# A change to a kernel

A Trainium2 kernel in Tile. Each change is traced through the code before it is run; then its result is given, and at the end why.

## The inputs

From the reference program:

~~~python
D_MODEL = 1024
BATCH = 1
SEQ = 256
DEPTH = 2
CHUNK = 64
HEAD_DIM = 128
MIX_WIDTH = D_MODEL
RET_WIDTH = MIX_WIDTH // 2
SB_WIDTH = MIX_WIDTH - RET_WIDTH
N_RET_HEADS = RET_WIDTH // HEAD_DIM
N_SB_HEADS = SB_WIDTH // HEAD_DIM
D_FF = ((8 * D_MODEL // 3 + 255) // 256) * 256
SB_BLOCK = 128
ROPE_BASE = 10000.0
EPS = 1e-6
IN_WIDTHS = (RET_WIDTH, RET_WIDTH, RET_WIDTH, RET_WIDTH, SB_WIDTH, SB_WIDTH, SB_WIDTH)
IN_WIDTH = sum(IN_WIDTHS)
IN_SPLITS = tuple(int(c) for c in np.cumsum(IN_WIDTHS)[:-1])
GRID_W = 64
CTX_LEN = 256
N_MOD = 9
D_FF_2 = int(math.ceil(8 * D_MODEL / 3 / 128)) * 128
FFN_RES = 0.5
NEG_INF = -1e30
A_WIDTH = D_MODEL // 4
A_HEADS = 4
A_HEAD_DIM = A_WIDTH // A_HEADS
CHUNK_2 = 128
B_WIDTH = D_MODEL // 2
B_HEADS = 4
B_V_DIM = B_WIDTH // B_HEADS
B_QK_DIM = B_V_DIM // 2
C_WIDTH = D_MODEL // 4
C_HEAD_DIM = 64
C_HEADS = C_WIDTH // C_HEAD_DIM
C_KV_HEADS = 2
C_GROUP = C_HEADS // C_KV_HEADS
WINDOW = 128
BLK = 128
W_UV_A = 2 * A_WIDTH
def setup_inputs(seed=0):
    out = dict(first_inputs(seed))
    for name, value in second_inputs(seed + 1).items():
        if name != "x":
            out[name + "_2"] = value
    return out
def setup_inputs(seed=0):
    import zlib
    import numpy as np
    out = dict(_drawn_inputs(seed))
    spreads = {}
    factors = {'ret_norm_g': 5.776,
     'sb_norm_g': 3.325,
     'norm2_g': 3.087,
     'final_g': 2.813,
     'norm_pre_2': 4.546,
     'norm_post_2': 5.186,
     'gmlp_v_gain_2': 25.357,
     'gmlp_b_s_2': 73.425,
     'diff_subln_2': 200.0,
     'swa_sink_2': 8.0}
    for name, (base, spread) in spreads.items():
        noise = np.random.default_rng([zlib.crc32(name.encode()), seed]).standard_normal(out[name].shape)
        drawn = base * np.exp(spread * noise) if base else spread * noise
        out[name] = __import__('jax').numpy.asarray(drawn.astype(out[name].dtype))
    for name, factor in factors.items():
        out[name] = (out[name] * factor).astype(out[name].dtype)
    return out
~~~

## The kernel

This version passes the check below. Parts that the changes do not touch are left out, as marked.

~~~python
import math
from contextlib import ExitStack
import numpy as np
import concourse.bass as bass
import concourse.tile as tile
from concourse import mybir
from concourse._compat import with_exitstack
F32 = mybir.dt.float32
F32R = mybir.dt.float32r
I32 = mybir.dt.int32
AF = mybir.ActivationFunctionType
ALU = mybir.AluOpType
AX = mybir.AxisListType
PSUM = bass.MemoryType.PSUM
P = 128
D = 1024
S = 256
KT = D // P
DEPTH = 2
DFF = 2816
NJ = DFF // P
EPS = 1e-6
NMOD = 9
IN1 = 3584
GC = 256
GW = 1024
R_SLOTS = 5
RAW_SLOTS = 3
LOOK = 12000.0
DIST = 2
# ... lines 31 to 37 stand in the diff
N_BASE = 256
C_COS1 = 0
C_SIN1 = 256
N_ROPE1 = 512
C_TRI = 0
C_VALID = 128
C_NEG = 256
C_ONED = 384
N_SB1 = 512
C_COS2 = 0
C_SIN2 = 256
C_ROT2 = 512
C_BAND = 640
N_C2 = 1152
N_DEC = 4 * 384
TABLES = (("base", N_BASE), ("rope1", N_ROPE1), ("sb1", N_SB1), ("c2", N_C2), ("dec", N_DEC))
def const_tables():
    f = np.float32
    t = {n: np.zeros((P, w), f) for n, w in TABLES}
    base, rope1, sb1, c2, dec = (t[n] for n, _ in TABLES)
# ... lines 58 to 75 left out
    ang2 = np.concatenate([ar, ar, ac, ac], axis=1).T
    c2[:, C_COS2:C_COS2 + S] = np.tile(np.cos(ang2), (2, 1))
    c2[:, C_SIN2:C_SIN2 + S] = np.tile(np.sin(ang2), (2, 1))
    for m in range(P):
        if (m // 16) % 2 == 0:
            c2[m + 16, C_ROT2 + m] = -1.0
        else:
            c2[m - 16, C_ROT2 + m] = 1.0
    k = np.arange(S)[None, :]
    for b in range(2):
        q = b * P + i[:, None]
        c2[:, C_BAND + b * S:C_BAND + (b + 1) * S] = np.where(np.abs(q - k) <= 128, 0.0, -1e30)
# ... lines 88 to 101 left out
class Unit:
    def __init__(self, pe, fn, grans, deps, stream):
        self.pe, self.fn, self.grans, self.deps, self.stream = pe, fn, grans, deps, stream
        self.start = self.end = None
class Stream(list):
    __hash__ = object.__hash__
    def __init__(self, name, prio):
        super().__init__()
        self.name, self.prio = name, prio
    def add(self, pe, fn, grans=(), deps=()):
        u = Unit(pe, fn, tuple(grans), tuple(deps), self)
        for g in u.grans:
            g.left += 1
        self.append(u)
        return u
def plan(streams, r_slots):
    pos = {s: 0 for s in streams}
    t = 0.0
    order, grans = [], []
# ... lines 121 to 124 left out
    while any(pos[s] < len(s) for s in streams):
        best = None
        for s in streams:
# ... lines 128 to 132 left out
            for d, lat in u.deps:
# ... lines 134 to 136 left out
                start = max(start, d.end + lat)
# ... lines 138 to 141 left out
            for g in u.grans:
                if g.idx is None:
                    j = len(grans) + n_new - r_slots
# ... lines 145 to 159 left out
        assert best is not None, [(s.name, pos[s], len(s)) for s in streams]
        _, s, u, start = best
        pos[s] += 1
        for g in u.grans:
            if g.idx is None:
                g.idx = len(grans)
# ... lines 166 to 169 left out
                gready.append(avail)
                gfree.append(None)
                g.start = start
                left[g.idx] = g.left
                grans.append(g)
# ... lines 175 to 177 left out
        for g in u.grans:
# ... lines 179 to 181 left out
        order.append(u)
    return order, grans
@with_exitstack
def tile_two_blocks(ctx: ExitStack, tc, io, out):
    nc = tc.nc
    V, A, PE, G = nc.vector, nc.scalar, nc.tensor, nc.gpsimd
    ctx.enter_context(tc.manual_schedule())
    cpool = ctx.enter_context(tc.tile_pool(name="cpool", bufs=1))
    raw_p = ctx.enter_context(tc.tile_pool(name="raw_p", bufs=RAW_SLOTS))
    hl_p = ctx.enter_context(tc.tile_pool(name="hl_p", bufs=R_SLOTS))
    wk = ctx.enter_context(tc.tile_pool(name="wk", bufs=1))
    sm = ctx.enter_context(tc.tile_pool(name="sm", bufs=4))
    ps_mm = ctx.enter_context(tc.tile_pool(name="ps_mm", bufs=8, space=PSUM))
    cst = cpool.tile([P, N_BASE], F32, name="cst")
    ident = cst[:, C_ID:C_ID + 128]
    onec = cst[:, C_ONE:C_ONE + 128]
    dr = ctx.enter_context(tc.tile_pool(name="dr", bufs=1, space=bass.MemoryType.DRAM))
    res = [wk.tile([P, 2, D], F32, name=f"res{c}") for c in range(2)]
    X, H = 0, 1
    vecs = cpool.tile([P, 320], F32, name="vecs")
    V_N1, V_N2, V_FIN, V_RET, V_SB, V_SUB = 0, 16, 32, 40, 48, 56
    V_C, V_PRE, V_POST, V_BM = 58, 74, 122, 170
    sc = cpool.tile([P, 2, KT], F32, name="sc")
    modt = [cpool.tile([P, 2, 72], F32, name=f"modt{l}") for l in range(DEPTH)]
# ... lines 206 to 215 left out
    def t2k(shape, name):
        return wk.tile(shape, F32, tag="t2k", name=name, bufs=4)
    def t1k(shape, name):
        return wk.tile(shape, F32, tag="t1k", name=name, bufs=4)
    def at_ps(shape, name):
        return ps_mm.tile(shape, F32, tag="mm", name=name)
    def mm_ps(shape, name):
        return ps_mm.tile(shape, F32, tag="mm", name=name)
# ... lines 224 to 229 left out
    def mm3(ps, lh, ll, rh, rl, first, last):
        PE.matmul(ps, lh, rh, start=first, stop=False)
        PE.matmul(ps, lh, rl, start=False, stop=False)
        PE.matmul(ps, ll, rh, start=False, stop=last)
# ... lines 234 to 243 left out
    def rsqrt_small(v):
# ... lines 245 to 248 left out
        V.tensor_single_scalar(y.bitcast(I32), v.bitcast(I32), 1, op=ALU.logical_shift_right)
# ... lines 250 to 252 left out
        for _ in range(3):
# ... lines 254 to 264 left out
        V.tensor_scalar(v, ps, inv, EPS, op0=ALU.mult, op1=ALU.add)
        return rsqrt_small(v)
    def bcast(rb, y):
        for j in range(y.shape[1]):
            PE.matmul(rb[:, j * P:(j + 1) * P], y[:, j:j + 1].to_broadcast([P, P]), ident,
                      start=True, stop=True)
    def sq_piece(c, b, e, src):
        if b == 0 and e == 0:
            ssq[c] = sm.tile([P, 2, 2], F32, tag=f"ssq{c}", name="ssq", bufs=2)
# ... lines 274 to 276 left out
    def rstd_tok(c):
        v = sm.tile([P, 16], F32, tag="rs_v", name="rs_v")[:, :2]
        V.tensor_add(v, ssq[c][:, :, 0], ssq[c][:, :, 1])
        V.tensor_scalar(v, v, 1.0 / D, EPS, op0=ALU.mult, op1=ALU.add)
        return rsqrt_small(v)
    def pre_units(st, c, gain_of, shift_of, deps):
        box = {}
        def head():
            r = rstd_tok(c)
            z = wk.tile([P, 2, D], F32, tag=f"A{c}", name=f"z{c}")
# ... lines 287 to 291 left out
        def tr(i):
            def fn():
                if i == 0:
                    ytile[c] = wk.tile([P, 2, KT, S], F32R, tag=f"y{c}", name=f"y{c}")
                y, z = ytile[c], box["z"]
                ps = mm_ps([P, 2, S], "mm_y")
                for j in range(2):
                    k = 2 * i + j
                    for b in range(2):
                        PE.transpose(ps[:, j, b * P:(b + 1) * P], z[:, b, k * P:(k + 1) * P], ident)
                for j in range(2):
                    k = 2 * i + j
                    if shift_of is None:
                        A.activation(y[:, 0, k, :], ps[:, j, :], AF.Copy, scale=gain_of(k))
                        V.scalar_tensor_tensor(y[:, 1, k, :], ps[:, j, :], gain_of(k), y[:, 0, k, :],
                                               op0=ALU.mult, op1=ALU.subtract)
                    else:
                        A.activation(y[:, 0, k, :], ps[:, j, :], AF.Identity, bias=shift_of(k), scale=gain_of(k))
                        t = t1k([P, S], "t")
                        V.scalar_tensor_tensor(t, ps[:, j, :], gain_of(k), y[:, 0, k, :],
                                               op0=ALU.mult, op1=ALU.subtract)
                        V.tensor_scalar_add(y[:, 1, k, :], t, shift_of(k))
            return fn
        d = [(u, 3000.0)]
        for i in range(4):
            u = st.add(4 * MM, tr(i), deps=d)
# ... lines 318 to 320 left out
        def fn():
            r = rstd_tok(c)
            for b in range(2):
                for e in range(2):
                    t = t2k([P, 512], "t2")
                    V.scalar_tensor_tensor(t, fo[c][b][e], r[:, b:b + 1], ctab[c][:, e * 512:(e + 1) * 512],
                                           op0=ALU.mult, op1=ALU.mult)
                    V.tensor_add(rpiece(c, b, e), rpiece(c, b, e), t)
                    sq_piece(c, b, e, rpiece(c, b, e))
        return st.add(0, fn, deps=deps)
    def coef_unit(st, l, c, j):
        def fn():
            ctab[c] = wk.tile([P, D], F32, tag=f"coef{c}", name=f"coef{c}")
            r = (2 * j + c) * 8
            G.dma_start(ctab[c], coefd[l][r:r + 8, :].rearrange("k p -> (k p)").unsqueeze(0).to_broadcast([P, D]))
        st.add(0, fn, deps=[(mod_done[l, j], 3000.0)])
    def row_units(st, c, gp, src_of, first, last, mode, deps):
        u = None
        order = ((0, 0), (0, 1), (1, 0), (1, 1)) if last else ((0, 0), (1, 0), (0, 1), (1, 1))
        for n_, (b, e) in enumerate(order):
            def fn(b=b, e=e, n_=n_):
                if first and n_ == 0:
                    if mode == "sb":
                        t = wk.tile([P, 2, D], F32, tag=f"A{c}", name=f"fo{c}")
                        fo[c] = [[t[:, x, y * 512:(y + 1) * 512] for y in range(2)] for x in range(2)]
                    else:
                        fo[c] = [[None, None], [None, None]]
                if mode == "sb":
                    ps = mm_ps([P, 512], "mm_r")
                else:
                    if first:
                        fo[c][b][e] = mm_ps([P, 512], "mm_f")
                    ps = fo[c][b][e]
                op, cl = (True, True) if mode == "sb" else (first, last)
                for k in range(2):
                    xh, xl = (t[:, b * P:(b + 1) * P] for t in src_of(k))
                    mm3(ps, xh, xl, wsl(gp[e], 0, k, 0, 512), wsl(gp[e], 1, k, 0, 512),
                        op and k == 0, cl and k == 1)
                if mode == "sb":
                    if first:
                        A.copy(fo[c][b][e], ps)
                    else:
                        V.tensor_add(fo[c][b][e], fo[c][b][e], ps)
                elif mode == "res" and last:
                    V.tensor_add(rpiece(c, b, e), rpiece(c, b, e), ps)
                if last:
                    sq_piece(c, b, e, rpiece(c, b, e) if mode == "res" else fo[c][b][e])
            u = st.add(6 * MM5, fn, grans=[gp[e]], deps=deps if n_ == 0 else ())
        return u
    def ffn(st, c, gg, gu, gd, mode, dep, pace):
        abox = {}
        cols = {}
        def col(j):
            def fn():
                y = ytile[c]
                ps = mm_ps([P, 2, S], "mm_c")
                proj(ps[:, 0, :], gg[j], y)
                proj(ps[:, 1, :], gu[j], y)
                sg = t1k([P, S], "sg")
                A.activation(sg, ps[:, 0, :], AF.Silu)
                a = t1k([P, S], "a")
                V.tensor_mul(a, sg, ps[:, 1, :])
                if j == 0:
                    abox["t"] = wk.tile([P, 4, 2, S], F32R, tag=f"B{c}", name=f"a{c}")
                hl = abox["t"][:, j % 4]
                A.copy(hl[:, 0, :], a)
                V.tensor_sub(hl[:, 1, :], a, hl[:, 0, :])
                abox[j] = hl
            cols[j] = st.add(48 * MM, fn, grans=[gg[j], gu[j]], deps=[dep] if j == 0 else ())
            pace.append(cols[j])
# ... lines 391 to 395 left out
                             [(cols[2 * s + 1], 2200.0)])
        for j in range(NJ):
            col(j)
            if j >= 2 and j % 2 == 0:
                row(j // 2 - 1)
        return row(NJ // 2 - 1)
    def load_m(ap, n):
        return [Gran(ap[:, i * P:(i + 1) * P].rearrange("(k p) n -> p k n", p=P), "m") for i in range(n)]
    def load_k(ap, n):
        return [[Gran(ap[512 * e:512 * (e + 1), i * GC:(i + 1) * GC].rearrange("(k p) n -> p k n", p=P), "k")
                 for e in range(2)] for i in range(n)]
    def load_rows(ap, n):
        return [[Gran(ap[i * GC:(i + 1) * GC, 512 * e:512 * (e + 1)].rearrange("(k p) n -> p k n", p=P), "row")
                 for e in range(2)] for i in range(n)]
    def load_mix(ap, n, kcols):
        return [load_k(ap[:, i * GC:(i + 1) * GC], 1)[0] if i in kcols else load_m(ap[:, i * GC:(i + 1) * GC], 2)
                for i in range(n)]
    sx = Stream("x", 2)
# ... lines 414 to 419 stand in the diff
    def start0():
        nc.sync.dma_start(cst, io["tab_base"])
        for b in range(2):
            nc.sync.dma_start(res[X][:, b, :], io["x"][0, b * P:(b + 1) * P, :])
        for n, tag in (("rope1", "kc"), ("sb1", "vc"), ("dec", "B1")):
            T1[n] = wk.tile([P, dict(TABLES)[n]], F32, tag=tag, name="tab_" + n)
            G.dma_start(T1[n], io["tab_" + n])
        rows = t2k([P, 4, P], "rows")
        r0, r1, r2, r3 = (rows[:, i, :] for i in range(4))
        def ld(r, at, src, n):
            G.dma_start(r[at:at + n, :], src)
        ld(r0, V_N1, io["norm1_g"].rearrange("l (k p) -> (l k) p", p=P), 16)
        ld(r0, V_N2, io["norm2_g"].rearrange("l (k p) -> (l k) p", p=P), 16)
        ld(r0, V_FIN, io["final_g"].rearrange("(k p) -> k p", p=P), 8)
        ld(r0, V_RET, io["ret_norm_g"].rearrange("l (k p) -> (l k) p", p=P), 8)
        ld(r0, V_SB, io["sb_norm_g"].rearrange("l (k p) -> (l k) p", p=P), 8)
        ld(r0, V_SUB, io["diff_subln_2"], 2)
        ld(r0, V_C, io["c_2"].rearrange("o (k p) -> (o k) p", p=P), 8)
# ... lines 438 to 440 left out
        ld(r2, 0, io["b_mod_2"][0].rearrange("(k p) -> k p", p=P), 72)
        ld(r3, 0, io["b_mod_2"][1].rearrange("(k p) -> k p", p=P), 72)
        lp = t2k([P, DEPTH, 4, 64], "lp")
        G.dma_start(lp.rearrange("p l i d -> p (l i d)"),
                    io["diff_lambda_2"].rearrange("l i d -> (l i d)").unsqueeze(0).to_broadcast([P, DEPTH * 256]))
        G.dma_start(sinkt.rearrange("p l h -> p (l h)"),
                    io["swa_sink_2"].rearrange("l h -> (l h)").unsqueeze(0).to_broadcast([P, DEPTH * 4]))
        tok["rows"] = [r0, r1, r2, r3]
        tok["lp"] = lp
        nc.sync.dma_start(res[H], io["ctx_2"][0].rearrange("(b p) d -> p b d", p=P))
    def start1():
        for b in range(2):
            for e in range(2):
                sq_piece(X, b, e, rpiece(X, b, e))
        rows = tok["rows"]
        ps = at_ps([P, 512], "at_v")
        n = [(0, 74), (74, 96), (170, 72), (242, 72)]
        for r, (at, m) in zip(rows, n):
            PE.transpose(ps[:, at:at + m], r[:m, :], ident[:m, :m])
        A.copy(vecs[:, :314], ps[:, :314])
    def start2():
        A.activation(sc.rearrange("p c k -> p (c k)"), vecs[:, V_C:V_C + 16], AF.Silu)
# ... lines 463 to 465 left out
        sl = sm.tile([P, DEPTH, 2], F32, tag="sl", name="sl", bufs=1)
        V.tensor_reduce(sl, pr, axis=AX.X, op=ALU.add)
        el = sm.tile([P, DEPTH, 2], F32, tag="el", name="el", bufs=1)
        A.activation(el, sl, AF.Exp)
        for l in range(DEPTH):
# ... lines 471 to 473 left out
            V.tensor_scalar_mul(subg[:, l:l + 1], vecs[:, V_SUB + l:V_SUB + l + 1], 1.0 - li)
    sx.add(0, start0)
    u_s1 = sx.add(4 * MM, start1)
    u_s2 = sx.add(0, start2)
    mod_done = {}
    totals = {}
    def mod_units(l, lo, hi, pace, after, buffers):
        wm = io["w_mod_2"][l]
        M = {}
        g0, g1 = 8 * lo, 8 * hi
        def load(g):
            if g < g1:
                i, k = divmod(g, 8)
                G.dma_start(M["raw"][g % len(M["raw"])], wm[k * P:(k + 1) * P, i * D:(i + 1) * D])
        def part(g):
            i, k = divmod(g, 8)
            def fn():
                if g == g0:
                    M["raw"], M["acc"] = buffers()
                    for n in range(len(M["raw"])):
                        load(g + n)
# ... lines 495 to 517 stand in the diff
                cf = sm.tile([P, 2, KT], F32, tag="cf", name="cf", bufs=1)
                pre = vecs[:, V_PRE + (l * 3 + j) * 8:V_PRE + (l * 3 + j) * 8 + 8]
                post = vecs[:, V_POST + (l * 3 + j) * 8:V_POST + (l * 3 + j) * 8 + 8]
                i1, i2 = (3 * j + 1) * 8, (3 * j + 2) * 8
                for c in range(2):
                    V.scalar_tensor_tensor(gain[l][c][:, j, :], modt[l][:, c, i1:i1 + 8], 1.0, pre,
                                           op0=ALU.add, op1=ALU.mult)
                    V.scalar_tensor_tensor(cf[:, c, :], modt[l][:, c, i2:i2 + 8],
                                           0.5 if j != 1 else 1.0, post, op0=ALU.mult, op1=ALU.mult)
                ps = st_ps("st_c")
                PE.transpose(ps[0:16, :P], cf.rearrange("p c k -> p (c k)"), ident)
                t = t1k([P, S], "cft")
                A.copy(t[0:16, :P], ps[0:16, :P])
                G.dma_start(coefd[l][16 * j:16 * j + 16, :], t[0:16, :P])
            return fn
# ... lines 533 to 545 stand in the diff
        return lambda k: modt[l][:, c, 24 * j + k:24 * j + k + 1]
    def split_o(c, k, n, src):
        o = otile[c]
        A.copy(o[:, 0, k:k + n, :], src)
        V.tensor_sub(o[:, 1, k:k + n, :], src, o[:, 0, k:k + n, :])
    def block1_layer(l, dep):
        gw = load_mix(io["w_in"][l], IN1 // GC, (4, 5, 12, 13))
        B = {}
        def alloc1():
            kq = wk.tile([P, 2, 4, S], F32, tag="k2", name="kq")
            vg = wk.tile([P, 2, 4 * S], F32, tag="v2", name="vg1")
            skq = wk.tile([P, 2, 4, S], F32, tag="A0", name="skq")
            svo = wk.tile([P, 2, 4 * S], F32, tag="A1", name="svo")
            B["rk"], B["rq"], B["sk"], B["sq"] = kq[:, 0], kq[:, 1], skq[:, 0], skq[:, 1]
            B["rv"] = vg[:, 0].rearrange("p (b n) -> p b n", b=2)
            B["rg"] = vg[:, 1].rearrange("p (h n) -> p h n", h=4)
            B["sv"] = svo[:, 0].rearrange("p (b n) -> p b n", b=2)
            B["ro"] = B["so"] = svo[:, 1].rearrange("p (h n) -> p h n", h=4)
        u = pre_units(sx, X, lambda k: vecs[:, V_N1 + 8 * l + k:V_N1 + 8 * l + k + 1], None, dep)
        first = [(u, 2500.0)]
        ev = {}
        def rope(name, gi):
            def fn():
                ps = mm_ps([P, 2, S], "mm_c")
                for m in range(2):
                    proj(ps[:, m, :], gw[gi][m], ytile[X])
                hb = gi % 2
                if gi == 2:
                    alloc1()
                dst = B[name][:, 2 * hb:2 * hb + 2, :]
                t2 = t2k([P, 2, S], "rt")
                cos = T1["rope1"][:, C_COS1:C_COS1 + S].unsqueeze(1).to_broadcast([P, 2, S])
                V.tensor_mul(dst, ps, cos)
                for a, b in ((0, 64), (64, 0)):
                    sn = T1["rope1"][b:b + 64, C_SIN1:C_SIN1 + S].unsqueeze(1).to_broadcast([64, 2, S])
                    V.tensor_mul(t2[a:a + 64], ps[b:b + 64], sn)
                V.tensor_add(dst, dst, t2)
            return fn
        def plain(name, gi, scale):
            def fn():
                ps = mm_ps([P, 2, S], "mm_c")
                for m in range(2):
                    proj(ps[:, m, :], gw[gi][m], ytile[X])
                hb = gi % 2
                dst = B[name][:, 2 * hb:2 * hb + 2, :]
                if name == "rg":
                    A.activation(dst, ps, AF.Silu)
                elif scale != 1.0:
                    A.mul(dst, ps, scale)
                else:
                    A.copy(dst, ps)
            return fn
        def tokm(name, gi):
            def fn():
                ps = mm_ps([P, 2, GC], "mm_c")
                proj_t(ps, gw[gi], ytile[X])
                hb = gi % 2
                A.copy(B[name][:, :, hb * GC:(hb + 1) * GC], ps)
            return fn
        order = [(rope("rk", 2), 2, "rk0"), (rope("rq", 0), 0, "rq0"), (tokm("rv", 4), 4, "rv0"),
# ... lines 606 to 610 left out
        for fn, gi, nm in order:
            ev[nm] = sx.add(48 * MM, fn, grans=gw[gi], deps=first)
            first = ()
        def av(ps, v, h, w):
            PE.matmul(ps[:, :S], v[:, 0, h * P:(h + 1) * P], w[:, 0:S], start=True, stop=False)
            PE.matmul(ps[:, P:S], v[:, 1, h * P:(h + 1) * P], w[:, S:S + P], start=False, stop=True)
        def scores(ps, k, q, h):
            PE.matmul(ps[:, 0:S], k[:, h, 0:P], q[:, h, :], start=True, stop=True)
            PE.matmul(ps[:, S:S + P], k[:, h, P:S], q[:, h, P:S], start=True, stop=True)
        ret = []
        for h in range(4):
# ... lines 622 to 627 left out
            u1 = sat.add(1.5 * MM4, r1, deps=[(ev[f"rk{h // 2}"], 4000.0), (ev[f"rq{h // 2}"], 4000.0)])
            def r2(h=h):
                if h == 0:
                    B["rq2"] = wk.tile([P, 4, S], F32, tag="wt", name="rq2", bufs=2)
# ... lines 632 to 634 left out
            u2 = sat.add(1.5 * MM4, r2, deps=[(u1, 1200.0), (ev[f"rv{h // 2}"], 1000.0)])
            def r3(h=h):
                ps = at_ps([P, 512], "at_m")
                PE.matmul(ps[:, :S], T1["sb1"][:, C_ONED:C_ONED + P], B["ro"][:, h, :], start=True, stop=True)
                V.tensor_sub(B["ro"][:, h, :], B["ro"][:, h, :], ps[:, :S])
                A.activation(B["rq2"][:, h, :], B["ro"][:, h, :], AF.Square)
            ret.append(sat.add(MM4, r3, deps=[(u2, 1000.0)]))
        def head_stats(src, name):
            def f():
                ps = st_ps("st_h")
                for h in range(4):
                    for b in range(2):
                        PE.matmul(ps[:, 2 * h + b:2 * h + b + 1], B[src][:, h, b * P:(b + 1) * P], onec[:, 0:1],
# ... lines 648 to 651 left out
        for h in range(4):
            def s1(h=h):
                ps = at_ps([P, 512], "at_z")
                scores(ps, B["sk"], B["sq"], h)
                if h % 2 == 0:
                    B["zz"] = wk.tile([P, 2, 384], F32, tag="p", name="z", bufs=3)
# ... lines 658 to 669 left out
            u1 = sat.add(1.5 * MM4, s1, deps=[(ev[f"sk{h // 2}"], 1500.0), (ev[f"sq{h // 2}"], 1500.0)])
            def s2(h=h):
# ... lines 672 to 674 left out
                PE.matmul(ps[:, 0:S], tri, sp[:, 0:S], start=True, stop=False)
                PE.matmul(ps[:, P:S], onec, sp[:, S:S + P], start=False, stop=True)
                PE.matmul(ps[:, S:S + P], tri, sp[:, S:S + P], start=True, stop=True)
                V.tensor_sub(z, z, ps[:, :384])
                A.activation(z, z, AF.Exp)
            u2 = sat.add(2 * MM4, s2, deps=[(u1, 4500.0)])
            def s3(h=h):
                if h == 0:
                    B["sq2"] = wk.tile([P, 4, S], F32, tag="wt", name="sq2", bufs=2)
# ... lines 684 to 687 left out
            sbu.append((u1, u2, h, s3))
        def rapply():
            otile[X] = wk.tile([P, 2, KT, S], F32R, tag="y0", name="o0")
            for hb in range(2):
# ... lines 692 to 694 left out
                for j in range(2):
                    h = 2 * hb + j
                    V.scalar_tensor_tensor(t[:, j, :], B["ro"][:, h, :],
                                           vecs[:, V_RET + 4 * l + h:V_RET + 4 * l + h + 1],
                                           rb[:, j * S:(j + 1) * S], op0=ALU.mult, op1=ALU.mult)
                V.tensor_mul(t, t, B["rg"][:, 2 * hb:2 * hb + 2, :])
                split_o(X, 2 * hb, 2, t)
        def sapply():
            for hb in range(2):
# ... lines 704 to 706 left out
                for j in range(2):
                    h = 2 * hb + j
                    V.scalar_tensor_tensor(t[:, j, :], B["so"][:, h, :],
                                           vecs[:, V_SB + 4 * l + h:V_SB + 4 * l + h + 1],
                                           rb[:, j * S:(j + 1) * S], op0=ALU.mult, op1=ALU.mult)
                split_o(X, 4 + 2 * hb, 2, t)
        ur = sat.add(8 * MM4 / 2, head_stats("rq2", "rrs"), deps=[(ret[-1], 1200.0)])
        ura = sat.add(8 * MM4 / 2, rapply, deps=[(ur, 1800.0), (ev["rg1"], 1500.0)])
        u3 = None
        for u1, u2, h, s3 in sbu:
            u3 = sat.add(1.5 * MM4, s3, deps=[(u2, 1200.0), (ev[f"sv{h // 2}"], 1000.0)])
        us = sat.add(8 * MM4 / 2, head_stats("sq2", "srs"), deps=[(u3, 1500.0)])
        usa = sat.add(8 * MM4 / 2, sapply, deps=[(us, 1800.0)])
        go = load_rows(io["w_out"][l], 4)
        for i in range(4):
            dep = [(ura, 2500.0)] if i == 0 else ([(usa, 2500.0)] if i == 2 else ())
            def src(k, i=i):
                o = otile[X]
                return o[:, 0, 2 * i + k, :], o[:, 1, 2 * i + k, :]
            u = row_units(sx, X, go[i], src, i == 0, i == 3, "res", dep)
        u = pre_units(sx, X, lambda k: vecs[:, V_N2 + 8 * l + k:V_N2 + 8 * l + k + 1], None, [(u, 1000.0)])
        if l == DEPTH - 1:
            def fg():
                ctab[X] = wk.tile([P, D], F32, tag="coef0", name="fing")
                G.dma_start(ctab[X], io["final_g"].unsqueeze(0).to_broadcast([P, D]))
            sx.add(0, fg)
        u = ffn(sx, X, load_m(io["w_gate"][l], NJ), load_m(io["w_up"][l], NJ),
                load_rows(io["w_down"][l], 11), "res", (u, 1500.0), pace0)
        return [(u, 1000.0)], usa
    dep = [(u_s1, 0.0)]
    for l in range(DEPTH):
        dep, usa1 = block1_layer(l, dep)
    def fin_norm():
        r = rstd_tok(X)
        for b in range(2):
            for e in range(2):
                V.scalar_tensor_tensor(rpiece(X, b, e), rpiece(X, b, e), r[:, b:b + 1],
                                       ctab[X][:, e * 512:(e + 1) * 512], op0=ALU.mult, op1=ALU.mult)
# ... lines 745 to 758 stand in the diff
    C2 = {}
    def open2():
        for b in range(2):
            for e in range(2):
# ... lines 763 to 769 stand in the diff
        nk = 4 if c == X else 2
        n = nk * P
        n0 = nk - 2
        half = slice(S, 2 * S) if c == X else slice(0, S)
        ev = {}
        late = []
        def flush():
            while late:
                late.pop(0)()
        def colps(gi):
            ps = mm_ps([P, 2, S], "mm_c")
            for m in range(2):
                proj(ps[:, m, :], gw[gi][m], ytile[c])
            return ps
        def rope2(dst, src, m):
            ps = at_ps([P, 2, S], "at_r")
            for j in range(m):
                PE.matmul(ps[:, j, :], C2["t"][:, C_ROT2:C_ROT2 + P], src[:, j, :], start=True, stop=True)
            cos = C2["t"][:, C_COS2:C_COS2 + S].unsqueeze(1).to_broadcast([P, m, S])
            sin = C2["t"][:, C_SIN2:C_SIN2 + S].unsqueeze(1).to_broadcast([P, m, S])
# ... lines 790 to 793 left out
        def step(name, fn, g, deps=(), after=None):
            u = main.add(48 * MM, fn, grans=g, deps=deps)
# ... lines 796 to 799 left out
            if after is not None:
                late.append(lambda: ev.__setitem__(name, main.add(2 * MM4, after, deps=[(u, 1000.0)])))
        def alloc():
            at = wk.tile([P, KT, S], F32, tag=f"A{c}", name=f"at{c}")
            bt = wk.tile([P, KT, S], F32, tag=f"B{c}", name=f"bt{c}")
            B["q"], B["qc"], B["cos"] = at[:, 0:4], at[:, 4:6], at[:, 6:8]
            B["bo"], B["gv"], B["gu"] = bt[:, 0:4], bt[:, 4:6], bt[:, 6:8]
            if c == H:
                K2["k"] = wk.tile([P, 4, 512], F32, tag="k2", name="k2")
                K2["v"] = wk.tile([P, 4, 512], F32, tag="v2", name="v2")
                K2["kc"] = wk.tile([P, 512], F32, tag="kc", name="kc")
                K2["vc"] = wk.tile([P, 4, P], F32, tag="vc", name="vc")
        def roped(name, gi, dst_of, scale, nop, deps=()):
            box = {}
            def fn():
                if name == "kb0":
                    alloc()
                ps = colps(gi)
                t = dst_of() if c == H else t2k([P, 2, S], "kr")
                if scale == 1.0:
                    A.copy(t, ps)
                else:
                    A.mul(t, ps, scale)
                box["t"] = t
            def after():
                rope2(dst_of(), box["t"], 2)
            step(name, fn, gw[gi], deps, after if c == X else None)
        def vb(i):
            def fn():
                ps = mm_ps([P, 2, GC], "mm_c")
                proj_t(ps, gw[7 + i], ytile[c])
                A.copy(K2["v"][:, n0:n0 + 2, i * GC:(i + 1) * GC], ps)
            step(f"vb{i}", fn, gw[7 + i])
        def kcvc():
            box = {}
            def fn():
                ps = colps(9)
                t = t2k([P, 2, S], "kcr")
                A.copy(t, ps)
                box["t"] = t
            def after():
                t = box["t"]
                ps = at_ps([P, 512], "at_t")
                for b in range(2):
                    PE.transpose(ps[:, b * P:(b + 1) * P], t[:, 1, b * P:(b + 1) * P], ident)
                A.copy(K2["vc"][:, n0:n0 + 2, :].rearrange("p b n -> p (b n)"), ps[:, :S])
                if c == X:
                    rope2(K2["kc"][:, half].unsqueeze(1), t[:, 0:1, :], 1)
# ... lines 848 to 850 left out
        def uvv():
            def fn():
                ps = mm_ps([P, 2, GC], "mm_c")
                proj_t(ps, gw[1], ytile[c])
                vf = B["gv"]
                A.activation(vf, ps, AF.Gelu_apprx_tanh)
                v = vf.rearrange("p b n -> p (b n)").rearrange("p (a d) -> p a d", d=64)
                q = t2k([P, 8, 64], "t2")
                V.tensor_mul(q, v, v)
                ss = sm.tile([P, 8], F32, tag="gss", name="gss", bufs=2)
                V.tensor_reduce(ss, q, axis=AX.X, op=ALU.add)
                r = rstd_from(ss, 8, 1.0 / 64)
                V.tensor_mul(v, v, r.unsqueeze(2).to_broadcast([P, 8, 64]))
                V.tensor_mul(vf, vf, K2["vg"].unsqueeze(1).to_broadcast([P, 2, GC]))
            step("v", fn, gw[1])
        def uvu():
            def fn():
                A.activation(B["gu"], colps(0), AF.Gelu_apprx_tanh)
            step("u", fn, gw[0])
        roped("kb0", 5, lambda: K2["k"][:, 0:2, half], 1.0, 1, [dep] + ([(totals[l, 8], 0.0)] if c == H else []))
# ... lines 871 to 877 left out
        if c == H or l == DEPTH - 1:
            def layer_consts():
                ws = t2k([P, 4, P], "wsr")
                nc.sync.dma_start(ws, io["gmlp_w_s_2"][l].rearrange("h p q -> p h q"))
                vb_ = wk.tile([P, 512], F32, tag="vgbs", name="vgbs")
                K2["vg"] = vb_[:, :GC]
                K2["bs"] = vb_[:, GC:].rearrange("p (i n) -> p i n", i=2)
                G.dma_start(K2["vg"], io["gmlp_v_gain_2"][l].rearrange("h d -> (h d)").unsqueeze(0).to_broadcast([P, GC]))
                for h in range(4):
                    G.dma_start(K2["bs"][(h % 2) * 64:(h % 2) * 64 + 64, h // 2, :],
                                io["gmlp_b_s_2"][l, h].unsqueeze(0).to_broadcast([64, P]))
                K2["wsr"] = ws
            u = main.add(0, layer_consts)
            def wst():
                ps = at_ps([P, 4, P], "at_w")
                for h in range(4):
                    PE.transpose(ps[:, h, :], K2["wsr"][:, h, :], ident)
                K2["ws"] = wk.tile([P, 4, P], F32, tag="ws", name="ws")
                A.copy(K2["ws"], ps)
            late.append(lambda: main.add(4 * MM, wst))
# ... lines 898 to 903 left out
        def ptile():
            return wk.tile([P, 2, 512], F32, tag="p", name="p", bufs=3)
        def soft(p, ps, extra=None):
            m = sm.tile([P, 1], F32, tag="m", name="m", bufs=8)
            V.tensor_reduce(m, ps[:, :n], axis=AX.X, op=ALU.max, negate=True)
            if extra is not None:
                V.scalar_tensor_tensor(m, extra, -1.0, m, op0=ALU.mult, op1=ALU.min)
            s = sm.tile([P, 1], F32, tag="s", name="s", bufs=8)
            A.activation(p[:, :n], ps[:, :n], AF.Exp, bias=m, accum_out=s)
            if extra is not None:
                e = sm.tile([P, 1], F32, tag="e", name="e", bufs=8)
# ... lines 915 to 917 left out
        def recip(se):
# ... lines 919 to 921 left out
            r = sm.tile([P, 1], F32, tag="r", name="r", bufs=8)
            V.reciprocal(r, s)
            return r
        def transpose_w(w, wt, b):
            ps = at_ps([P, 4, P], "at_t")
            for j in range(nk):
                PE.transpose(ps[:, j, :], w[:, j * P:(j + 1) * P], ident)
            A.copy(wt[:, :nk, b * P:(b + 1) * P], ps[:, :nk, :])
        items = []
        for h in range(4):
            for b in range(2):
                def sc(h=h, b=b):
                    pt = ptile()
                    for m in range(2):
                        ps = at_ps([P, 512], "at_s")
                        PE.matmul(ps[:, :n], B["q"][m * 64:m * 64 + 64, h, b * P:(b + 1) * P],
# ... lines 938 to 946 left out
                def trp(h=h, b=b):
                    if b == 0:
                        B["wt", h] = wk.tile([P, 4, S], F32, tag="wt", name="wt", bufs=2)
                    transpose_w(B["w"].pop(0), B["wt", h], b)
                def avf(h=h):
                    ps = at_ps([P, 512], "at_o")
                    for j in range(nk):
                        PE.matmul(ps[:, :S], K2["v"][:, j, h * P:(h + 1) * P], B["wt", h][:, j, :],
# ... lines 955 to 958 left out
                def bst(h=h):
                    if h == 0:
                        B["brv"] = sm.tile([P, 8], F32, tag=f"brv{c}", name="brv", bufs=1)
                    ps = st_ps("st_h")
                    for e in range(2):
                        PE.matmul(ps[:, e:e + 1], B["bq"][:, e * P:(e + 1) * P], onec[:, 0:1], start=True, stop=True)
                    V.tensor_scalar(B["brv"][:, 2 * h:2 * h + 2], ps[:, 0:2], 1.0 / P, EPS, op0=ALU.mult, op1=ALU.add)
                d = [(ev[f"kb{h // 2}"], 3000.0), (ev[f"qb{h // 2}"], 3000.0)]
                items.append((2 * MM4 * n / 256, sc, d, (tr, trp),
                              (avf, [(ev["vb0"], 1000.0), (ev["vb1"], 1000.0)], bst) if b == 1 else None))
        for v in range(2):
            for g in range(2):
                for b in range(2):
                    hh = v * 2 + g
                    def sc(v=v, g=g, b=b, hh=hh):
                        ps = at_ps([P, 512], "at_s")
                        PE.matmul(ps[:, :n], B["qc"][v * 64:v * 64 + 64, g, b * P:(b + 1) * P],
                                  K2["kc"][v * 64:v * 64 + 64, 0:n], start=True, stop=True)
                        if c == X:
# ... lines 978 to 983 left out
                    def trp(hh=hh, b=b):
                        if b == 0:
                            B["wtc", hh] = wk.tile([P, 4, S], F32, tag="wt", name="wtc", bufs=2)
                        transpose_w(B["w"].pop(0), B["wtc", hh], b)
                    def avc(v=v, g=g, hh=hh):
                        ps = at_ps([P, 512], "at_c")
                        sl = slice(g * 64, g * 64 + 64)
                        for j in range(nk):
                            PE.matmul(ps[sl, :S], K2["vc"][:, j, v * 64:v * 64 + 64],
# ... lines 993 to 995 left out
                    items.append((MM4 * n / 256, sc, d, (tr, trp), (avc, [], None) if b == 1 else None))
        scu = []
        extra = list(kvdeps)
        def add_sc(i):
            scu.append(sat.add(items[i][0], items[i][1], deps=items[i][2] + extra))
# ... lines 1001 to 1005 left out
        for i in range(len(items)):
            tv = sat.add(0, items[i][3][0], deps=[(scu[i], 1500.0)])
            if i + DIST < len(items):
                add_sc(i + DIST)
            tu = sat.add(nk * MM, items[i][3][1], deps=[(tv, 1500.0)])
# ... lines 1011 to 1013 left out
            if items[i][4]:
                av, ad, bst = items[i][4]
                def go_av(av=av, ad=ad, bst=bst, tu=tu):
                    u = sat.add(nk * MM4, av, deps=[(tu, 1200.0)] + ad)
                    if bst is not None:
                        post.append(lambda: sat.add(MM4, bst, deps=[(u, 1000.0)]))
                    return u
                post.append(go_av)
# ... lines 1022 to 1025 left out
        def gm():
            ps = at_ps([P, 2, 2, P], "at_g")
            for b in range(2):
                for h in range(4):
                    PE.matmul(ps[(h % 2) * 64:(h % 2) * 64 + 64, h // 2, b, :], B["gv"][:, b, h * 64:h * 64 + 64],
                              K2["ws"][:, h, :], start=True, stop=True)
            t = t2k([P, 2, 2, P], "t2")
            for i in range(2):
                V.tensor_add(t[:, i], ps[:, i], K2["bs"][:, i, :].unsqueeze(1).to_broadcast([P, 2, P]))
            tf = t.rearrange("p i b n -> p i (b n)")
            V.tensor_mul(tf, tf, B["gu"])
            otile[c] = wk.tile([P, 2, KT, S], F32R, tag=f"y{c}", name=f"o{c}")
# ... lines 1038 to 1040 left out
        ug = sat.add(8 * MM4 / 2, gm, deps=[(ev["v"], 5000.0), (ev["u"], 1500.0), (last, 800.0)])
# ... lines 1042 to 1049 left out
        uba = sat.add(8 * MM4 / 2, bapply, deps=[(ug, 3500.0)])
        return {0: (ug, 2500.0), 3: (ug, 3500.0), 1: (uba, 2500.0), 2: (uba, 2500.0)}, ev
    cur = {X: [(u_fin, 4500.0)], H: [(u_open, 3000.0)] + [(u, 0.0) for u, _ in dep]}
    pace = {}
    for l in range(DEPTH):
# ... lines 1055 to 1064 left out
        for c, main in ((H, sh), (X, sx)):
            mode = "sb" if c == H else XMODE
            u = pre_units(main, c, mgain(l, c, 0), mshift(l, c, 0), cur[c] + [(mod_done[l, 0], 1500.0)])
# ... lines 1068 to 1072 left out
            u = pre_units(main, c, mgain(l, c, 1), mshift(l, c, 1), [(u, 5500.0), (mod_done[l, 1], 1500.0)])
# ... lines 1074 to 1078 left out
                hev = ev
                if last:
                    continue
            for n_, i in enumerate((0, 3, 1, 2)):
                def src(k, i=i, c=c):
                    o = otile[c]
                    return o[:, 0, 2 * i + k, :], o[:, 1, 2 * i + k, :]
                u = row_units(main, c, go[i], src, n_ == 0, n_ == 3, mode, [od[i]])
            att_end[l, c] = od[1][0]
            u = post_units(main, c, [(u, 1000.0)])
            u = pre_units(main, c, mgain(l, c, 2), mshift(l, c, 2), [(u, 5500.0), (mod_done[l, 2], 1500.0)])
            coef_unit(main, l, c, 2)
            u = ffn(main, c, *f1, "ps" if last else mode, (u, 1500.0), pace.setdefault((l, c, 1), []))
            u = post_units(main, c, [(u, 1000.0)])
            cur[c] = [(u, 5500.0)]
        if l == 0:
            mod_units(1, 0, 4, pace[0, H, 1][1:21], [(att_end[0, X], 0.0)], mod_buf2)
    def finish():
# ... lines 1097 to 1103 stand in the diff
    PW = GW // NP
    def emit_dma():
        while st["dma"] < len(grans) and st["dma"] - RAW_SLOTS < st["piece"] // NP:
            g = grans[st["dma"]]
            r = raw_p.tile([P, GW], F32, tag="raw", name="raw")
            rv = r.rearrange("p (k n) -> p k n", k={"m": 8, "k": 4, "row": 2}[g.kind])
            if isinstance(g.ap, list):
                for e, ap in enumerate(g.ap):
                    nc.sync.dma_start(rv[:, :, 64 * e:64 * e + 64], ap)
            else:
                nc.sync.dma_start(rv, g.ap)
            raws[st["dma"]] = r
            st["dma"] += 1
    def emit_piece():
        i, p = divmod(st["piece"], NP)
        g = grans[i]
        if p == 0:
            g.hl = hl_p.tile([P, 2, GW], F32R, tag="hl", name="hl")
# ... lines 1122 to 1129 left out
    used = {g.idx: g.left for g in grans}
    first = True
    for u in order:
        need = max([g.idx for g in u.grans], default=-1)
        while not first and st["piece"] < NP * len(grans):
            i, p = divmod(st["piece"], NP)
            if i >= R_SLOTS and used[i - R_SLOTS] > 0:
                assert i > need
                break
            if i > need and u.start < grans[i].start - LOOK + p * 700.0:
# ... lines 1140 to 1142 left out
        for g in u.grans:
# ... lines 1144 to 1151 left out
def kernel(**inputs):
# ... lines 1153 to 1164 left out
    out = nc.dram_tensor("out_0_dram", (1, S, D), F32, kind="ExternalOutput").ap()
# ... lines 1166 to 1169 left out
~~~

## The check

Each version is built for the chip and then run in the instruction-level simulator with its race detector on. The run must end, and the outputs must be finite and agree with the reference within bounds. A version can fail by a data race, a semaphore race, a deadlock, NaN or inf, wrong values, a read of memory that it has not written, or a refusal by the build. The simulator fills memory that was never written with NaN and refuses most reads of bytes that still belong to an earlier tile. Tile gives a tile its slot at its first write; tiles of one tag take their slots in the order in which the code first writes them, while other ready work may be reordered; a deadlock over slots is found when the kernel is built. The race detector takes semaphore waits and drains, with what follows from them, as order. Queue order serves between TensorE's matmuls and transposes, except in the row-tile case below; on another engine it does not order a compute instruction's write after an earlier compute instruction's read, whatever the distance. It also counts as data races, when nothing orders them, two engines on one PSUM bank and 32-partition quadrant, reads included; two matmuls from different row tiles of one tiling mode into one bank and quadrant; and two Pool instructions in which different Q7 cores both read or both write the same 16 partitions, the cores being counted from each operand's start partition. A wait on an engine's compute instruction covers its earlier compute instructions. Most reads of SBUF or PSUM bytes last written under another tensor's name are refused, padding included.

## Change 1, to the kernel above

~~~diff
--- before.py
+++ after.py
@@ -31,7 +31,7 @@
 MM = 112.0
 MM5 = 215.0
 XMODE = "ps"
-MOD_LAT = (9000.0, 1000.0)
+MOD_LAT = (9000.0, 5000.0)
 MM4 = 432.0
 C_ID = 0
 C_ONE = 128
@@ -414,6 +414,7 @@
     sh = Stream("h", 0)
     sat = Stream("att", 1)
     smod = Stream("mod", -1)
+    stot = Stream("tot", -2)
     tok = {}
     T1 = {}
     pace0, pace1 = [], []
@@ -495,23 +496,21 @@
                 r = M["raw"][g % len(M["raw"])]
                 for c in range(2):
                     if k == 0:
-                        V.tensor_scalar_mul(M["acc"][c], r, sc[:, c, k:k + 1])
+                        V.tensor_scalar_mul(M["acc"][i % 2][c], r, sc[:, c, k:k + 1])
                     else:
-                        V.scalar_tensor_tensor(M["acc"][c], r, sc[:, c, k:k + 1], M["acc"][c],
+                        V.scalar_tensor_tensor(M["acc"][i % 2][c], r, sc[:, c, k:k + 1], M["acc"][i % 2][c],
                                                op0=ALU.mult, op1=ALU.add)
                 load(g + len(M["raw"]))
             return fn
-        def total(i):
-            def fn():
-                for c in range(2):
-                    for e in range(2):
-                        ps = mm_ps([P, 4, P], "mm_t")
-                        for j in range(4):
-                            PE.transpose(ps[:, j, :], M["acc"][c][:, (4 * e + j) * P:(4 * e + j + 1) * P], ident)
-                        V.tensor_reduce(modt[l][:, c, 8 * i + 4 * e:8 * i + 4 * e + 4], ps, axis=AX.X, op=ALU.add)
-                bm = vecs[:, V_BM + 72 * l + 8 * i:V_BM + 72 * l + 8 * i + 8]
-                V.tensor_add(modt[l][:, :, 8 * i:8 * i + 8], modt[l][:, :, 8 * i:8 * i + 8],
-                             bm.unsqueeze(1).to_broadcast([P, 2, 8]))
+        def total(i, c, e):
+            def fn():
+                ps = mm_ps([P, 4, P], "mm_t")
+                m = modt[l][:, c, 8 * i + 4 * e:8 * i + 4 * e + 4]
+                for j in range(4):
+                    PE.transpose(ps[:, j, :], M["acc"][i % 2][c][:, (4 * e + j) * P:(4 * e + j + 1) * P], ident)
+                V.tensor_reduce(m, ps, axis=AX.X, op=ALU.add)
+                at = V_BM + 72 * l + 8 * i + 4 * e
+                V.tensor_add(m, m, vecs[:, at:at + 4])
             return fn
         def fin(j):
             def fn():
@@ -533,13 +532,18 @@
         for g in range(g0, g1):
             dep = [(pace[(g - g0) * len(pace) // (g1 - g0)], 0.0)] + after
             i, k = divmod(g, 8)
-            if k == 0 and g > g0:
-                dep.append((totals[l, i - 1], MOD_LAT[1]))
+            if k == 0 and i >= lo + 2:
+                dep.append((totals[l, i - 2], 1000.0))
             u = smod.add(0, part(g), deps=dep)
             if k == 7:
-                u = totals[l, i] = smod.add(16 * MM, total(i), deps=[(u, MOD_LAT[0])])
+                lat = MOD_LAT[0]
+                for c in range(2):
+                    for e in range(2):
+                        u = stot.add(4 * MM, total(i, c, e), deps=[(u, lat)])
+                        lat = MOD_LAT[1]
+                totals[l, i] = u
                 if i % 3 == 2:
-                    mod_done[l, i // 3] = smod.add(MM, fin(i // 3), deps=[(u, 7000.0)])
+                    mod_done[l, i // 3] = stot.add(MM, fin(i // 3), deps=[(u, MOD_LAT[0])])
     def mgain(l, c, j):
         return lambda k: gain[l][c][:, j, k:k + 1]
     def mshift(l, c, j):
@@ -745,14 +749,15 @@
                 sq_piece(X, b, e, rpiece(X, b, e))
     u_fin = sx.add(0, fin_norm, deps=dep)
     def mod_buf1():
-        t = wk.tile([P, 4, D], F32, tag="y1", name="modbuf")
-        r = wk.tile([P, D], F32, tag="coef1", name="modraw")
-        return [t[:, 0, :], t[:, 1, :], r], [t[:, 2, :], t[:, 3, :]]
+        a = wk.tile([P, 2, 2, D], F32, tag="y1", name="modacc")
+        r = [wk.tile([P, D], F32, tag="coef1", name="modraw"), wk.tile([P, N_C2], F32, tag="c2", name="modraw")]
+        return [t[:, 0:D] for t in r], [[a[:, x, 0, :], a[:, x, 1, :]] for x in range(2)]
     def mod_buf2():
-        r = [wk.tile([P, D], F32, tag="wt", name="modraw", bufs=2) for _ in range(2)]
-        t = wk.tile([P, 2, D], F32, tag="k2", name="modr2")
+        r = wk.tile([P, 2, D], F32, tag="k2", name="modraw")
+        r2 = [wk.tile([P, D], F32, tag="p", name="modraw", bufs=3) for _ in range(2)]
         a = wk.tile([P, 2, D], F32, tag="v2", name="modacc")
-        return r + [t[:, 0, :], t[:, 1, :]], [a[:, 0, :], a[:, 1, :]]
+        a2 = [wk.tile([P, D], F32, tag="wt", name="modacc", bufs=2) for _ in range(2)]
+        return [r[:, 0, :], r[:, 1, :]] + r2, [[a[:, 0, :], a[:, 1, :]], a2]
     mod_units(0, 0, 4, pace0[1:19] + pace0[23:41], [(u_s2, 0.0)], mod_buf1)
     K2 = {}
     att_first, att_end = {}, {}
@@ -763,7 +768,7 @@
                 sq_piece(H, b, e, rpiece(H, b, e))
         C2["t"] = wk.tile([P, N_C2], F32, tag="c2", name="tab_c2")
         G.dma_start(C2["t"], io["tab_c2"])
-    u_open = sh.add(0, open2, deps=[(usa1, 0.0), (mod_done[0, 0], 1000.0)])
+    u_open = sh.add(0, open2, deps=[(usa1, 0.0), (mod_done[0, 0], 1000.0), (totals[0, 3], 0.0)])
     ORDER = [5, 6, 7, 8, 9, 2, 3, 4, 1, 0]
     def attn2(l, c, main, gw, kv_only, dep, kvdeps):
         B = {}
@@ -1097,7 +1102,7 @@
         for b in range(2):
             nc.sync.dma_start(out[0, b * P:(b + 1) * P, :], res[X][:, b, :])
     sx.add(0, finish, deps=cur[X])
-    order, grans = plan([sx, sat, sh, smod], R_SLOTS)
+    order, grans = plan([sx, sat, sh, smod, stot], R_SLOTS)
     st = {"dma": 0, "piece": 0}
     raws = {}
     NP = 2
~~~

### Trace

1. Hunks in diff order.
- `MOD_LAT` second entry goes from 1000.0 to 5000.0, a planner estimate only.
- `stot = Stream("tot", -2)` adds a fifth planner stream.
- `part` indexes `M["acc"][i % 2][c]`. `total(i)` becomes `total(i, c, e)`: one PSUM bank of tag "mm", 4 columns of `modt`, 4 bias columns of `vecs`.
- The part-to-total dependency becomes `totals[l, i - 2]`. Four totals per `i`, and `fin`, go to `stot`.
- `mod_buf1`: tag "y1" `[P,2,2,D]` holds accumulators; "coef1" and "c2" hold raws.
- `mod_buf2`: raws in "k2" and two "p" slots; accumulators in "v2" and two "wt" slots.
- `u_open` gains `(totals[0, 3], 0.0)`. `plan` gets the fifth stream.

2. `MOD_LAT` and the stream. Latencies enter only through `start = max(start, d.end + lat)`. They choose an emission order and carry no synchronisation. Could a wrong order give a race? Tile derives waits from tile accesses in emission order, so the danger is a reader emitted before its writer, or a new tile of a tag emitted before the old tile's last access. Those are tested below. `Stream` keeps `object.__hash__`, so `pos` handles a fifth key. The scoring lines of `plan` that use `prio` are left out; the printed priorities already include a negative one.

3. Indices of `part`. Call `mod_units(0, 0, 4, ...)` has g0=0, g1=32.
- g=0: i=0, k=0. The buffers are made, and with two raws load(0) and load(1) go to raw[0] and raw[1]. `tensor_scalar_mul` writes acc[0][0] and acc[0][1]; load(2) then refills raw[0], which both multiplies have just read.
- g=8: i=1, k=0 writes acc[1][c], a fresh region, with no total needed.
- g=16: i=2, k=0 overwrites acc[0]. Its dependency is totals[0,0], the last of the four units for i=0, so all four transposing units are emitted earlier. Tile orders V's write after PE's reads.
- g=31: i=3, k=7; load(33) is skipped because 33 < 32 is false.
Every initialising write is `k == 0`, so no accumulator is read unwritten.
In `mod_buf2` there are four raws. A second range with g0=32 loads 32..35 into 32%4..35%4 = 0..3, all distinct. With g1=72, load(72) and above are skipped.

4. Values of `total`. For c=1, e=1, i=3 the transposes read columns (4+j)*128 to (5+j)*128, j=0..3, that is 512..1023. The output `ps` is [128,4,128], exactly 2048 bytes per partition, one bank. The reduce sums each column over the original partitions into `m`, columns 8*3+4 to 8*3+8 of `modt[l][:,1,:]`.
The bias start is V_BM + 72l + 28, four columns, matching e=1 of i=3. The old code added eight columns to both c; the new code adds four for each of (c,e), four times. Each element gets the bias once. The add reads what V's reduce just wrote; the Trainium skill, on VectorE, says the DRAIN does not make this safe without a semaphore, and Tile tracks this read-after-write on `modt`.
Shapes are [P,4] throughout. V reads one PSUM input in the reduce and none in the add. PE's fp32 transposes pair fp32 input, fp32 identity and fp32 output, as before.
Bank sharing: PE writes the bank, then V reads it, a tracked dependency. The tile is allocated and finished within one unit, so a single "mm" slot is enough where four per unit were used.

5. Order of `fin(j)`. It reads i=3j+1 and 3j+2; the shift columns of i=3j are read by `pre_units`, behind `mod_done`. For j=0 it is appended to `stot` after totals of i=0,1,2, and stream order keeps them earlier. It reads `modt` after all six bias adds for each c. `mod_done` still names it, so `pre_units` and `coef_unit` follow the gain writes and the `coefd` write. `cf` has one slot and is used within the unit.
Could parts and totals form a cycle in `plan`? part i needs total i-2, total i needs part(8i+7). The graph only goes forward, and neither carries grans.

6. `mod_buf1` lifetimes. "y1" is 4096 floats, equal to `ytile` [P,2,8,256]. "c2" takes N_C2=1152 floats, equal to `tab_c2`; `t[:, 0:D]` is written by DMA and only those 1024 columns are read. No tag grows.
Next users: "c2" by `open2`. Is its first write after the last read of the raw there? `u_open` now depends on totals[0,3], after part 31, the last raw reader. "y1" is next `ytile[H]`, in stream `sh` behind `u_open`; the last reader of the accumulators is total(3,1,1), exactly totals[0,3]. "coef1" is next used by H's coefficient unit in the same stream.
Would that wait close a cycle? Part 31 paces on list index 31*36//32 = 34, which is pace0[39], column 17 of X's layer-1 ffn. X's block 1 waits for nothing in `sh`. No cycle.

7. `mod_buf2` lifetimes at entry. Sizes: "k2" 2048 floats as `kq`; "p" 1024 as `ptile`; "v2" 2048 as `vg1`; "wt" 1024 as `wtc`. "p" has three slots, of which two are taken.
For layer 1 the first range starts after `att_end[0, X]`, which is `uba`. `uba` depends on `ug`, and `ug` on `last` of the attention items. The `p` tiles are consumed by the transposes ahead of the `av` units, so newly used "p" is freed no later than "wt".
For layer 0's later range, the call is left out. If it follows `usa1`, every `z` of tag "p" has been read by `s3`.
At exit, H's `kb0` depends on totals[l,8]. That is now the last of four, so `alloc` takes "k2" and "v2" after every modulation access, and in layer 0 H's scores take "p" and "wt" later still. X's attention follows in `sat`.

8. Delayed first writes: `a2` is named at the first part, but written at the next odd i. Could an attention tile of tag "wt" be written between? H's attention waits on totals[l,8], after that write, and X's comes behind H's. This closes.

9. Two ranges in sequence. Formerly total(3) preceded the next range's first part by stream order. Now i=4 and i=5 carry no total dependency, since `i >= lo + 2` is false. Can range 4..9 of layer 1 write the new "v2" tile before the old one's last read?
i=4 uses acc[0], "v2", whose last reader in the first range is total(2), because i=3 uses the "wt" pair. i=5 first writes the new "wt" tiles eight parts later, against total(3).
The second call and its pace are left out. If it paces on H's first ffn of layer 1, `pre_units(..., mod_done[l, 0])` puts it behind `fin(0)`, hence behind total(2). Total(3) has estimated gaps of 9000 plus three times 5000 ns after part 31, and the new i=5 is at least eight parts on. For layer 0 the ranges use different tags. No printed line makes an inversion, but the closing line is partly unseen.

10. Slot deadlock elsewhere: "mm" banks held by `fo` of X in mode "ps" are four of eight, and a total needs one, released within its unit. `coefd`, `cf` and `t1k` use is unchanged.

11. Weighing. Arithmetic, sizes and next-user dependencies hold. The riskiest new access is the DMA of `tab_c2` into tag "c2" after the raw buffer, closed by `(totals[0, 3], 0.0)`. The remaining doubt is the hand-over between the two layer-1 ranges in step 9, which would appear as a slot deadlock at build. The forecast is a pass.

Verdict before the run: it passes the check (chance of passing: 81 in 100).

### Result

The version passed the check.

## Why change 1 passed

A near version deadlocked:

~~~text
DeadlockException: Deadlock detected!
Tile tab_c2_6373 (needed by I-6374, InstDMACopy from kernel.py::770) is waiting for a slot of tag 'c2' of pool 'wk' (bufs=1); all of that tag's slots are held by modraw_1783.
Tile raw_6689 (needed by I-6690, InstDMACopy from kernel.py::1119) is waiting for a slot of tag 'raw' (without tag= or offset=, a tile's tag is its name) of pool 'raw_p' (bufs=3); all of that tag's slots are held by raw_6555, raw_6617, raw_6624.
If the tiles on a line above must be live at the same time, raise bufs= for their tag or give some of them another tag.
  line 1171, in kernel: with _tile.TileContext(nc) as tc:
~~~

From that version to this one:

~~~diff
--- before.py
+++ after.py
@@ -769,5 +769,5 @@
         C2["t"] = wk.tile([P, N_C2], F32, tag="c2", name="tab_c2")
         G.dma_start(C2["t"], io["tab_c2"])
-    u_open = sh.add(0, open2, deps=[(usa1, 0.0), (mod_done[0, 0], 1000.0)])
+    u_open = sh.add(0, open2, deps=[(usa1, 0.0), (mod_done[0, 0], 1000.0), (totals[0, 3], 0.0)])
     ORDER = [5, 6, 7, 8, 9, 2, 3, 4, 1, 0]
     def attn2(l, c, main, gw, kv_only, dep, kvdeps):
~~~

The easiest place to break is the hand-over of tag `"c2"`, which `mod_buf1` now uses for its second `modraw`. `open2` names `tab_c2` in the same single-slot tag and loads it with `G.dma_start`. The raw is read by `part(g)` until g=31, and its refills are also issued on `G`. The dependency `mod_done[0, 0]` covers only i=0, 1 and 2; parts 24 to 31 belong to i=3.

The new `(totals[0, 3], 0.0)` closes this. `totals[0, 3]` is the last of the four `total` units of i=3, the first of which depends on part 31. `plan` therefore places `open2` after every access to that raw.

The near version lacks only this term. Its message says `tab_c2_6373` waits for tag `'c2'`, held by `modraw_1783`, while `raw_6689` waits behind three held raws. Likely `open2` was emitted before the last parts, so later refills of `modraw` stood behind the waiting DMA on the Pool queue; the message does not print that whole cycle. The rule comes from the code and the message: a single-slot tag's slot frees only after the old tile's last access, so under `tc.manual_schedule()` a new tile of that tag emitted earlier on a queue that those accesses need cannot proceed.

In the kernel before the change, `mod_buf1` used only `"y1"` and `"coef1"`, and `mod_buf2` did not use `"c2"` either, so `"c2"` had no such owner.

On a chip. No chip run of this version is shown, and a pass in the simulator leaves that open.

The trace in hindsight. The forecast was right. Step 6 decided it: it asked whether the first write of `"c2"` follows the last raw read and closed that with `totals[0,3]`. Its numbers recount: 31*36//32 is 34, which is `pace0[39]`, column 17 of the second feed-forward. The pass settles the slot-deadlock doubt of step 9 for this plan, though the closing lines of the second layer-1 range stay unseen. Step 7's layer 0 later range and step 8's claim that X follows H also rest partly on left-out lines.

To carry over. When a scratch buffer moves into a single-slot tag, check that the next owner of that tag depends on the last access of the scratch tile, and not only on the result that the owner needs.
